# A change to a kernel

A Trainium2 kernel in raw Bass for eight cores. Each change is traced through the code before it is run; then its result is given, and at the end why.

## The inputs

From the reference program:

~~~python
D_MODEL = 1024
BATCH = 8
SEQ = 2048
DEPTH = 1
DEC_BATCH = 128
DEC_SEQ = 1
PAST_LEN = 8192
D_MIX = D_MODEL
D_REC = D_MIX // 2
N_REC_BLOCKS = 8
REC_BLOCK = D_REC // N_REC_BLOCKS
CONV_W = 4
LRU_C = 8.0
N_HEADS = 8
HEAD_DIM = 64
N_KV_HEADS = 2
GQA_GROUP = N_HEADS // N_KV_HEADS
D_ATTN = N_HEADS * HEAD_DIM
D_KV = N_KV_HEADS * HEAD_DIM
WINDOW = 128
ATTN_BLOCK = 128
D_FF = -(-8 * D_MODEL // (3 * 256)) * 256
D_IN = 2 * D_REC + D_ATTN + 2 * D_KV
IN_SPLITS = (D_REC, 2 * D_REC, 2 * D_REC + D_ATTN, 2 * D_REC + D_ATTN + D_KV)
EPS = 1e-6
def setup_inputs(seed: int = 0) -> dict:
    key = jax.random.key(seed)
    ks = jax.random.split(key, 24)
    f32 = jnp.float32
    w_buf = min(WINDOW, PAST_LEN)
    def nrm(k, shape, scale):
        return jax.random.normal(k, shape, f32) * scale
    def gain(k, shape):
        return 1.0 + 0.05 * jax.random.normal(k, shape, f32)
    a0 = jax.random.uniform(ks[14], (DEPTH, D_REC), f32, 0.9, 0.999)
    s = a0 ** (1.0 / LRU_C)
    lru_lambda = jnp.log(s) - jnp.log1p(-s)
    return {
        'x_prompt': nrm(ks[0], (BATCH, SEQ, D_MODEL), 1.0),
        'x_sample': nrm(ks[1], (DEC_BATCH, DEC_SEQ, D_MODEL), 1.0),
        'cache_k_win': nrm(ks[2], (DEPTH, DEC_BATCH, w_buf, N_KV_HEADS, HEAD_DIM), 1.0),
        'cache_v_win': nrm(ks[3], (DEPTH, DEC_BATCH, w_buf, N_KV_HEADS, HEAD_DIM), 1.0),
        'state_conv': nrm(ks[4], (DEPTH, DEC_BATCH, CONV_W - 1, D_REC), 1.0),
        'state_h': nrm(ks[5], (DEPTH, DEC_BATCH, D_REC), 0.5),
        'norm1_g': gain(ks[6], (DEPTH, D_MODEL)),
        'w_in': nrm(ks[7], (DEPTH, D_MODEL, D_IN), D_MODEL ** -0.5),
        'conv_w': nrm(ks[8], (DEPTH, CONV_W, D_REC), CONV_W ** -0.5),
        'conv_b': nrm(ks[9], (DEPTH, D_REC), 0.02),
        'gate_a_w': nrm(ks[10], (DEPTH, N_REC_BLOCKS, REC_BLOCK, REC_BLOCK), REC_BLOCK ** -0.5),
        'gate_a_b': nrm(ks[11], (DEPTH, D_REC), 0.02),
        'gate_x_w': nrm(ks[12], (DEPTH, N_REC_BLOCKS, REC_BLOCK, REC_BLOCK), REC_BLOCK ** -0.5),
        'gate_x_b': nrm(ks[13], (DEPTH, D_REC), 0.02),
        'lru_lambda': lru_lambda,
        'attn_sinks': nrm(ks[15], (DEPTH, N_HEADS), 0.5),
        'rec_norm_g': gain(ks[16], (DEPTH, D_REC)),
        'attn_norm_g': gain(ks[17], (DEPTH, D_ATTN)),
        'w_out': nrm(ks[18], (DEPTH, D_MIX, D_MODEL), D_MIX ** -0.5),
        'norm2_g': gain(ks[19], (DEPTH, D_MODEL)),
        'w_gate': nrm(ks[20], (DEPTH, D_MODEL, D_FF), D_MODEL ** -0.5),
        'w_up': nrm(ks[21], (DEPTH, D_MODEL, D_FF), D_MODEL ** -0.5),
        'w_down': nrm(ks[22], (DEPTH, D_FF, D_MODEL), D_FF ** -0.5),
        'final_norm_g': gain(ks[23], (D_MODEL,)),
    }
~~~

## The kernel

This version passes the check below. Parts that the changes do not touch are left out, as marked.

~~~python
from contextlib import ExitStack
import numpy as np
import concourse.bass as bass
import concourse.mybir as mybir
from concourse.bass_utils import run_bass_kernel_spmd
F32 = mybir.dt.float32
BF16 = mybir.dt.bfloat16
AF = mybir.ActivationFunctionType
ALU = mybir.AluOpType
AX = mybir.AxisListType
NCORES = 8
D = 1024
SEQ = 2048
NSMP = 16
DFF = 2816
NF = 22
HF = 11
EPS = 1e-6
TT = 512
NT = 4
NEG = -30000.0
SHARED = {
    "pe_smp": ("s_front", "s_z", "s_bd", "s_qt", "s_sc", "s_st", "s_pt", "s_pv", "s_gram", "s_wo"),
# ... lines 24 to 35 stand in the diff
    def __init__(self):
        self.value, self.step, self.first = {}, {}, True
    def start(self, nc, stack):
        self.nc, self.stack = nc, stack
        self.sems, self.count = {}, {}
        self.now, self.first = (-2, 0), not self.value
    def sem(self, name):
        if name not in self.sems:
            self.sems[name] = self.stack.enter_context(self.nc.semaphore("s_" + name))
        return self.sems[name]
    def done(self, name, *key, by=1):
        s = SEM_OF.get(name, name)
        self.count[s] = self.count.get(s, 0) + by
        self.value[(name, key)] = s, self.count[s]
        self.step[(name, key)] = self.now
        return self.sem(s), by
    def landed(self, name, *key):
        return self.done(name, *key, by=16)
    def after(self, name, *key):
        assert (name, key) in self.value or self.first, (name, key)
        s, value = self.value.get((name, key), (SEM_OF.get(name, name), 1))
        assert self.step.get((name, key), self.now) <= self.now, (name, key, self.step[(name, key)], self.now)
        return self.sem(s), value
# ... lines 59 to 64 left out
    def wait_ge(self, sem, value):
        if self.seen.get(sem.name, 0) < value:
            self.seen[sem.name] = value
            self.engine.wait_ge(sem, value)
class Banks:
# ... lines 70 to 74 left out
    def take(self, key, freed, among):
        i = min(range(among), key=self.since)
        assert self.since(i) <= self.tally.now, (key, self.tally.now, self.free)
        before, self.free[i] = self.free[i], freed
        self.place[key] = i
# ... lines 80 to 88 stand in the diff
          "wout": (39, 41, 51, 60), "n2": (53, 55, 57, 62), "n1": (29, 38, 48, 56), "xres": (12, 13, 14, 15)}
STARTS = {-1: {"kv": 9, "q": 10, "rg": (8, 20), "rstat": 35, "att": (12, 15, 18, 21, 24, 27, 30, 33), "tail": (37, 38, 39, 40),
               "wout": (42, 43, 44, 45), "n2": (44, 45, 46, 47), "n1": (26, 31, 36, 41)},
          0: {"kv": 0, "q": 1, "rg": (4, 18), "rstat": 33, "att": (10, 15, 20, 26, 34, 37, 40, 46), "tail": (36, 37, 45, 54),
# ... lines 93 to 98 left out
def timetable(t):
    u, plan = t + 1, []
    def task(start, stages, name, *args):
        plan.append((start, stages, name, args))
# ... lines 103 to 117 left out
    if t == -1:
        for s in range(4):
            task(s, 5, "norm", "n1", 0, s)
        task(4, 5, "norm", "sn", 0, 0)
# ... lines 122 to 138 stand in the diff
        at = STARTS[t]
        task(at["kv"], 5, "kv", u)
        for c in range(4):
            task(at["q"] + c, 2, "q", u, c)
        for pair in range(2):
# ... lines 144 to 157 left out
    for j in range(NSLOT[t]):
        side = [(name, j - start, *args) for start, stages, name, args in plan if 0 <= j - start < stages]
        ffn = [("ffn", j, t)] if 0 <= t < NT else []
# ... lines 161 to 165 left out
def emit(nc, T, places):
    done, landed, after, latest = T.done, T.landed, T.after, T.latest
    st = ExitStack()
    T.start(nc, st)
    def din(name, shape, dt=F32):
        return nc.dram_tensor(name, list(shape), dt, kind="ExternalInput").ap()
    def dout(name, shape):
        return nc.dram_tensor(name, list(shape), F32, kind="ExternalOutput").ap()
    xp_d = din("xp", [SEQ, D]); xs_d = din("xs", [NSMP, D])
# ... lines 175 to 182 stand in the diff
    ident_d = din("ident", [128, 128])
    mask_d = din("mask", [128, 2, 256])
    yp_d = dout("y_p", [SEQ, D]); ys_d = dout("y_s", [NSMP, D])
    pk_d = dout("p_k", [128, 128]); pv_d = dout("p_v", [128, 128])
# ... lines 187 to 203 stand in the diff
    GB = sb("GB", [128, 2, D])
    COLS = sb("COLS", [128, 64]); DER = sb("DER", [128, 32]); NSINK = sb("NSINK", [128, 8])
    PW = sb("PW", [128, 2])
    RES = [sb(f"RES{i}", [128, 4, D]) for i in range(2)]
# ... lines 208 to 211 left out
    FFT = sb("FFT", [128, HF * 512], BF16)
    TH = sb("TH", [128, 2, 512])
    XR = [sb(f"XR{i}", [128, 516]) for i in range(2)]
    XC = [sb(f"XC{i}", [128, 512]) for i in range(2)]
# ... lines 216 to 228 left out
    O2 = sb("O2", [128, 512], BF16)
    SM = sb("SM", [128, 96])
    XSMP = sb("XSMP", [NSMP, D])
    XTS = [sb(f"XTS{i}", [128, 8, NSMP], BF16) for i in range(2)]
    SZ = sb("SZ", [128, 560])
    FFTS = SZ[:, 0:176].bitcast(BF16).rearrange("p (f b) -> p f b", f=NF)
# ... lines 235 to 255 left out
    FB = [psum(f"FB{i}", [128, 512]) for i in range(4)]
    MB = Banks([psum(f"MB{i}", [128, 512]) for i in range(4)] + FB, places, T)
    STG = [RES[1][:, i, :] for i in range(4)]
# ... lines 259 to 262 left out
    def norm_of(kind, u, s):
        if kind in ("sn", "n2s", "fs"):
            a = {"sn": 76, "n2s": 78, "fs": 80}[kind]
            return XSMP[:, :], NSMP, a, a + 1, {"sn": None, "n2s": 0, "fs": 1}[kind]
        a = {"n1": 0, "n2": 8, "f": 16}[kind] + s
        src = XSTG[:, :] if kind == "n1" and u else RES[u % 2][:, s, :]
# ... lines 269 to 274 stand in the diff
        for t in range(-1, NT + 1):
            for n, (name, k, *args) in enumerate(timetable(t)):
                T.now = (t, n)
                if name in steps:
                    steps[name](k, *args)
    def pe_program(e):
# ... lines 281 to 287 left out
        def norm(k, kind, u, s):
            if k == 3 and kind not in ("f", "fs"):
                R = norm_of(kind, u, s)[1]
                pe.wait_ge(*after("xn", kind, u, s))
                pe.wait_ge(*after("idb"))
                ps = bf(take(("nt", kind, u, s), "xt", kind, u, s))
                x = XN[XNSLOT[(kind, u, s)]]
                for c in range(8):
                    ins = e.transpose(ps[:, c * 128:c * 128 + R], x[0:R, c * 128:(c + 1) * 128], IDB[0:R, 0:R])
# ... lines 297 to 303 stand in the diff
            ins.then_inc(*done("win", *key))
        def kv(k, u):
            if k == 0:
                pe.wait_ge(*after("xt", "n1", u, 3))
# ... lines 308 to 314 stand in the diff
                        ins = e.matmul(ps[:, i * 128:(i + 1) * 128], XT1[:, c, i * 128:(i + 1) * 128], WIN[:, V_, c, :], start=(c == 0), stop=(c == 7))
                ins.then_inc(*done("win", "v", u))
            if k == 2 and u == NT - 1:
# ... lines 318 to 321 left out
        def q(k, u, c):
            if k == 0:
                chunk(Q_ + c, ("q", u, c), "qb", u, c)
        def rg(k, u, a):
# ... lines 326 to 334 stand in the diff
                if u == 0:
                    pe.wait_ge(*after("bdx_c"))
                ps = take(("r", u, c), "tr", u, c)
                e.matmul(ps[:, :], BDA[:, c, :], XCB[c % 2][:, :], start=True, stop=True).then_inc(*done("bda", u, c))
            if k in (5, 7):
                c = a if k == 5 else b
# ... lines 341 to 349 stand in the diff
                ps = take(("gram", u), "gram", u, 3)
                for s in range(4):
# ... lines 352 to 355 left out
        def att(k, u, m):
            i, cp = m // 2, m % 2
            if k == 0:
                pe.wait_ge(*after("qb", u, 2 * cp + 1))
                pe.wait_ge(*after("kt", u))
                if u == 0:
                    pe.wait_ge(*after("l_mask"))
                    pe.wait_ge(*after("kvinit"))
                var = 1 if u == 0 and i == 0 else 0
                banks = [take(("sc", u, m, g), "exp", u, m, 2 * g + 1) for g in range(2)]
                k0 = blk(u, i) * 128
# ... lines 367 to 388 left out
        def tail(k, u, i):
            if k == 3:
                pe.wait_ge(*after("o2", u, i))
# ... lines 392 to 395 left out
        def wout(k, u, s):
            if k == 0:
                pe.wait_ge(*after("att", u, s))
                pe.wait_ge(*after("rec", u, 3))
                if u == 0:
                    pe.wait_ge(*after("woutc", 21))
                for dh in range(2):
                    ps = take(("wo", u, s, dh), "wo", u, s, dh)
                    for c in range(8):
                        x = (REC if c < 4 else ATT)[:, c % 4, s * 128:(s + 1) * 128]
                        ins = e.matmul(ps[:, :], x, WOUT[:, c, dh * 512:(dh + 1) * 512], start=(c == 0), stop=(c == 7))
                    ins.then_inc(*done("wout", u, s, dh))
        def ffn_smp(h, pair, n):
# ... lines 409 to 428 stand in the diff
                elif t or h:
                    pe.wait_ge(*(after("add", t, 0, 1, ib) if h else after("add", t - 1, 1, 1, ib)))
# ... lines 431 to 437 stand in the diff
                    ffn_smp(h, fl // 2, 2)
                return
            d = jj - 22
            if t == RT and d == 0:
# ... lines 442 to 455 stand in the diff
                ins.then_inc(*done("piece", p))
            if t == RT:
                if pc == 0:
                    take(("sd", h, dh), "s_add", h, dh)
# ... lines 460 to 466 stand in the diff
                pe.wait_ge(*after("s_ff", h, pair))
                ps = bf(take(("sft", h, pair), "s_ffts", h, pair))
                for q2 in range(2 if pair < 5 else 1):
                    ins = e.transpose(ps[:, q2 * NSMP:(q2 + 1) * NSMP], SFF[:, q2, :], IDB[0:NSMP, 0:NSMP])
                ins.then_inc(*done("s_ft", h, pair))
        def smp(_, k):
# ... lines 473 to 481 stand in the diff
                for c in range(8):
                    ins = e.matmul(ps[0:NSMP, :].rearrange("p (h j) -> p h j", h=4), XTS[0][:, c, :], WIN[:, Q_:Q_ + 4, c, :], start=(c == 0), stop=(c == 7))
# ... lines 484 to 545 left out
            if k in (25, 26, 27, 28):
                dh, n = divmod(k - 25, 2)
# ... lines 548 to 553 left out
    def act_program(e):
        T.now = (-2, 0)
        act = Waits(e)
        def norm(k, kind, u, s):
# ... lines 558 to 581 left out
        def kv(k, u):
# ... lines 583 to 594 left out
        def rg(k, u, a):
# ... lines 596 to 648 left out
        def tail(k, u, i):
# ... lines 650 to 656 left out
        def ffn(j, t):
            h, jj = divmod(j, 34)
            if jj < 22 and jj % 2:
                fl = jj // 2
                f = HF * h + fl
                act.wait_ge(*after("gate", t, f))
                if f >= 2:
                    act.wait_ge(*after("ffm", t, f - 2))
                e.activation(TH[:, f % 2, :], FB[2 * fl % 4][:, :], AF.Tanh, scale=0.5).then_inc(*done("th", t, f))
        def sffn(k, h, pair):
            n = 2 if pair < 5 else 1
            if k == 0:
                act.wait_ge(*after("s_up", h, pair))
                if h or pair:
                    act.wait_ge(*after("s_ff", *((h, pair - 1) if pair else (0, 5))))
                g = MB.of(("su", h, pair))[0:NSMP, :].rearrange("p (q g j) -> p q g j", q=2, g=2)
                e.activation(STH[:, 0:n, :], g[:, 0:n, 0, :], AF.Tanh, scale=0.5).then_inc(*done("s_fth", h, pair))
            if k == 3:
                act.wait_ge(*after("s_ft", h, pair))
# ... lines 676 to 684 stand in the diff
                act.wait_ge(*after("l_sst"))
                ps = MB.of(("s_front",))[:, 0:128].rearrange("p (g c b) -> p g c b", g=2, c=4)
                e.copy(SXR, ps[:, 0]).then_inc(*done("s_xr"))
                e.activation(SGX, ps[:, 1], AF.Gelu_apprx_tanh).then_inc(*done("s_gx"))
            if k == 2:
                act.wait_ge(*after("s_z", 0))
                e.activation(ZQ, MB.of(("s_zq",))[0:NSMP, :], AF.Identity, scale=0.125).then_inc(*done("s_zq"))
# ... lines 692 to 737 left out
    def dve_program(e):
        T.now = (-2, 0)
        dve = Waits(e)
        def norm(k, kind, u, s):
# ... lines 742 to 744 left out
            dve.wait_ge(*after("rs", kind, u, s))
            if kind in ("f", "fs"):
                dve.wait_ge(*after("l_gb"))
                e.scalar_tensor_tensor(src, src, SM[0:R, ro:ro + 1], GB[0:R, g, :], ALU.mult, ALU.mult).then_inc(*done("y", kind, u, s))
# ... lines 749 to 754 left out
            if g is None:
                e.tensor_scalar(XN[x][0:R, :], src, SM[0:R, ro:ro + 1], None, ALU.mult).then_inc(*done("xn", kind, u, s))
            else:
# ... lines 758 to 766 stand in the diff
            e.tensor_copy(BDX[:], XT2F[:, 1]).then_inc(*done("bdx_c"))
        def kv(k, u):
            if k == 1:
                dve.wait_ge(*after("win", "k", u))
                if u == 0:
                    dve.wait_ge(*after("kvinit"))
# ... lines 773 to 780 left out
        def rg(k, u, a):
            b = a + 1
            if k in (2, 3):
                c = a if k == 2 else b
                xr, xc = XR[c % 2], XC[c % 2]
# ... lines 786 to 817 left out
        def rstat(k, u):
# ... lines 819 to 823 left out
        def att(k, u, m):
# ... lines 825 to 847 left out
            if k == 6:
# ... lines 849 to 852 left out
                e.tensor_tensor(den, ps[:, :, 64], SM[:, o + 8:o + 12], ALU.add).then_inc(*done("den0", u, m))
# ... lines 854 to 856 left out
                if u or i >= 4:
                    before = (u, i - 2) if i >= 2 else (u - 1, i + 2)
                    dve.wait_ge(*after("sq", "o", *before))
                    dve.wait_ge(*after("o2", *before))
                dst = o1_of(u, i).rearrange("p (c g d) -> p g c d", c=4, g=2)[:, :, 2 * cp:2 * cp + 2, :]
# ... lines 862 to 874 stand in the diff
                    dve.wait_ge(*after("wout", u, s, dh))
                    e.scalar_tensor_tensor(x, MB.of(("wo", u, s, dh))[:, :], SM[:, 36 + s:37 + s], x, ALU.mult, ALU.add).then_inc(*done("wo", u, s, dh))
        def ffn(j, t):
            h, jj = divmod(j, 34)
            if jj <= 22 and jj >= 2 and jj % 2 == 0:
                fl = jj // 2 - 1
                f = HF * h + fl
                dve.wait_ge(*after("th", t, f))
                dve.wait_ge(*after("up", t, f))
                e.scalar_tensor_tensor(TH[:, f % 2, :], TH[:, f % 2, :], 1.0, FB[(2 * fl + 1) % 4][:, :], ALU.add, ALU.mult).then_inc(*done("thu", t, f))
                dve.wait_ge(*after("thu", t, f))
                e.scalar_tensor_tensor(FFT[:, fl * 512:(fl + 1) * 512], FB[2 * fl % 4][:, :], 0.5, TH[:, f % 2, :], ALU.mult, ALU.mult).then_inc(*done("ffm", t, f))
        def adds(k, t, h, dh):
            for s in range(4):
                x = RES[t % 2][:, s, dh * 512:(dh + 1) * 512]
                dve.wait_ge(*after("acc", t, h, dh, s))
                if h:
                    dve.wait_ge(*after("add", t, 0, dh, s))
# ... lines 893 to 899 stand in the diff
        def sffn(k, h, pair):
            n = 2 if pair < 5 else 1
            if k == 1:
                g = MB.of(("su", h, pair))[0:NSMP, :].rearrange("p (q g j) -> p q g j", q=2, g=2)
                dve.wait_ge(*after("s_fth", h, pair))
                e.scalar_tensor_tensor(STH[:, 0:n, :], STH[:, 0:n, :], 1.0, g[:, 0:n, 1, :], ALU.add, ALU.mult).then_inc(*done("s_fy", h, pair))
                dve.wait_ge(*after("s_fy", h, pair))
                if h or pair:
                    dve.wait_ge(*after("s_ft", *((h, pair - 1) if pair else (0, 5))))
                e.scalar_tensor_tensor(SFF[:, 0:n, :], g[:, 0:n, 0, :], 0.5, STH[:, 0:n, :], ALU.mult, ALU.mult).then_inc(*done("s_ff", h, pair))
        def smp(_, k):
            cols4 = lambda ap: ap.unsqueeze(2).broadcast_to([128, 4, NSMP])
            if k == 3:
                dve.wait_ge(*after("l_sst"))
                dve.wait_ge(*after("s_xr"))
                for j in range(4):
# ... lines 916 to 918 left out
                    e.tensor_tensor(STMP, src, cols4(COLS[:, j:16:4]), ALU.mult).then_inc(*done("s_cv", 2 * j))
# ... lines 920 to 985 left out
            if k in (26, 27, 28, 29):
                dh, n = divmod(k - 26, 2)
# ... lines 988 to 994 left out
        e.tensor_copy(IDB[:], IDF[:]).then_inc(*done("idb"))
        dve.wait_ge(*after("l_cols"))
        e.tensor_scalar(NSINK[:, 0:8], COLS[:, 48:56], -1.0, None, ALU.mult).then_inc(*done("nsink"))
        e.tensor_scalar(DER[:, 0:8], COLS[:, 20:28], 0.5, None, ALU.mult).then_inc(*done("der0"))
        dve.wait_ge(*after("der_l"))
        e.tensor_scalar(DER[:, 8:12], DER[:, 24:28], -4.0, None, ALU.mult).then_inc(*done("der_c", 0))
        e.tensor_scalar(DER[:, 12:16], DER[:, 24:28], -8.0, None, ALU.mult).then_inc(*done("der_c", 1))
# ... lines 1002 to 1004 left out
    def pool_program(e):
        T.now = (-2, 0)
        pool = Waits(e)
        def power(dst, src, n, scale, eps, expo, names, *key):
            e.tensor_scalar(src, src, scale, eps, ALU.mult, ALU.add).then_inc(*done(names[0], *key))
            pool.wait_ge(*after(names[0], *key))
            col = PW[0:src.shape[0], expo:expo + 1]
            e.tensor_tensor(dst, src, col if n == 1 else col.broadcast_to([src.shape[0], n]), ALU.pow).then_inc(*done(names[1], *key))
        def norm(k, kind, u, s):
# ... lines 1014 to 1017 left out
        def rg(k, u, a):
            if k in (11, 12):
# ... lines 1020 to 1022 left out
                e.tensor_tensor(TI[c % 2][:, :], TI[c % 2][:, :], TR[c % 2][:, :], ALU.mult).then_inc(*done("u", u, c))
            if k in (13, 14):
                c = a + k - 13
                pool.wait_ge(*after("hs", u, c))
                pool.wait_ge(*after("gx", u, c))
                if u:
                    pool.wait_ge(*after("wout", u - 1, 3, 1))
                e.tensor_tensor(REC[:, c, :], GX[c % 2][:, :], TI[c % 2][:, :], ALU.mult).then_inc(*done("rec", u, c))
        def rstat(k, u):
            if k == 2:
# ... lines 1033 to 1042 stand in the diff
                r = SM[:, 28 + i:29 + i]
# ... lines 1044 to 1066 stand in the diff
        e.memset(HCAR[:], 0.0).then_inc(*done("init"))
        e.memset(KT[:, 0:128], 0.0).then_inc(*done("kvinit"))
        e.memset(VTOK[:, 7, :, 0:64], 0.0).then_inc(*done("kvinit"))
# ... lines 1070 to 1110 stand in the diff
                e.dma_start(out=SMALL[:, 192:256], in_=h0t_d.rearrange("p c b -> p (c b)")).then_inc(*landed("l_sst"))
                for n in range(2):
                    e.dma_start(out=KCT[n], in_=ckt_d[:, 8 * n:8 * n + 8, :]).then_inc(*landed(f"l_kct{n}", n))
                e.dma_start(out=VC[0], in_=cvt_d[:, 0:8, :]).then_inc(*landed("l_vc0", 0))
        def copies(k):
            e.dma_start(out=scc_d, in_=sc_d[:, 1:3, :]).then_inc(*landed("o_smp", 2))
            e.dma_start(out=sk_d[:, 0:127, :], in_=ck_d[:, 1:128, :]).then_inc(*landed("o_smp", 3))
            e.dma_start(out=sv_d[:, 0:127, :], in_=cv_d[:, 1:128, :]).then_inc(*landed("o_smp", 4))
        def smp(_, k):
            if k == 4:
                sp.wait_ge(*after("s_zk"))
                e.dma_start(out=sk_d[:, 127, :], in_=ZKV[:, 0:128]).then_inc(*landed("o_smp", 0))
                e.dma_start(out=sv_d[:, 127, :], in_=ZKV[:, 128:256]).then_inc(*landed("o_smp", 1))
                e.dma_start(out=scx_d, in_=SXR).then_inc(*landed("o_scx"))
            if k == 8:
                sp.wait_ge(*after("s_sc", 0, 1))
                e.dma_start(out=VC[1], in_=cvt_d[:, 8:16, :]).then_inc(*landed("l_vc1", 1))
            if k == 12:
                sp.wait_ge(*after("s_h"))
                e.dma_start(out=sho_d, in_=SHS).then_inc(*landed("o_sh"))
        def norm(k, kind, u, s):
# ... lines 1132 to 1137 left out
        def xres(k, u, s):
            if u == 1 and s < 3:
                sp.wait_ge(*(after("s_sc", 1, 1) if s == 1 else after("s_pv")))
            elif u == 1:
                sp.wait_ge(*after("s_res", 1, 1))
                sp.wait_ge(*after("o_sh"))
                sp.wait_ge(*after("o_scx"))
            else:
                sp.wait_ge(*after(f"o_y{s}", u - 2))
            e.dma_start(out=RES[u % 2][:, s, :], in_=xp_d[u * TT + s * 128:u * TT + (s + 1) * 128, :]).then_inc(*landed(f"l_res{s}", u))
        def xstg(k, u, s):
            if s or u > 1:
                sp.wait_ge(*after("xn", "n1", *((u, s - 1) if s else (u - 1, 3))))
            if u == 2 and s == 0:
                sp.wait_ge(*after("s_pt"))
            e.dma_start(out=XSTG[:, :], in_=xp_d[u * TT + s * 128:u * TT + (s + 1) * 128, :]).then_inc(*landed("l_xstg", u, s))
        def kv(k, u):
            if k == 4 and u == NT - 1:
                sp.wait_ge(*after("kvo", 0))
                e.dma_start(out=pk_d, in_=KVOUT[:, 0, :]).then_inc(*landed("o_kv", 0))
                e.dma_start(out=pv_d, in_=KVOUT[:, 1, :]).then_inc(*landed("o_kv", 1))
        def wout(k, u, s):
            if k == 1 and u == NT - 1 and s == 3:
                sp.wait_ge(*after("hcar", u, 3))
# ... lines 1162 to 1176 stand in the diff
            e.dma_start(out=RES[0][:, s, :], in_=xp_d[s * 128:(s + 1) * 128, :]).then_inc(*landed(f"l_res{s}", 0))
# ... lines 1178 to 1185 stand in the diff
        sp.wait_ge(*after("o_kv", 3))
        sp.wait_ge(*after("o_smp", 4))
        sp.wait_ge(*after("o_scx"))
        sp.wait_ge(*after("o_sh"))
# ... lines 1190 to 1203 left out
def _host_consts():
    ident = np.eye(128, dtype=np.float32)
# ... lines 1206 to 1209 left out
    mask = np.stack([np.concatenate([prev, own], 1), np.concatenate([np.full((128, 128), NEG, np.float32), own], 1)], 1)
# ... lines 1211 to 1218 left out
def kernel(x_prompt, x_sample, cache_k_win, cache_v_win, state_conv, state_h,
# ... lines 1220 to 1224 left out
        _CACHE["nc"] = build_program()
    nc = _CACHE["nc"]
    ident, mask = _host_consts()
# ... lines 1228 to 1238 stand in the diff
        for c in range(4):
            bd[n, 0:64, c, 0:64] = w[2 * c]
            bd[n, 64:128, c, 64:128] = w[2 * c + 1]
    cols = np.zeros((128, 64), np.float32)
# ... lines 1243 to 1252 left out
    sinks = f32(attn_sinks).reshape(8)
    for cp in range(2):
        for g in range(2):
# ... lines 1256 to 1262 stand in the diff
    sc = f32(state_conv)[0]; sh = f32(state_h)[0]
    in_maps = []
    for c in range(NCORES):
# ... lines 1266 to 1279 left out
    return tuple(np.ascontiguousarray(o, dtype=np.float32) for o in out)
~~~

## The check

Each version is built for the chip and then run in the instruction-level simulator with its race detector on. The run must end, and the outputs must be finite and agree with the reference within bounds. A version can fail by a data race, a semaphore race, a deadlock, NaN or inf, wrong values, a read of memory that it has not written, or a refusal by the build. The simulator fills memory that was never written with NaN and refuses most reads of bytes that still belong to an earlier tile. The race detector takes semaphore waits and drains, with what follows from them, as order. Queue order serves between TensorE's matmuls and transposes, except in the row-tile case below; on another engine it does not order a compute instruction's write after an earlier compute instruction's read, whatever the distance. It also counts as data races, when nothing orders them, two engines on one PSUM bank and 32-partition quadrant, reads included; two matmuls from different row tiles of one tiling mode into one bank and quadrant; and two Pool instructions in which different Q7 cores both read or both write the same 16 partitions, the cores being counted from each operand's start partition. A wait on an engine's compute instruction covers its earlier compute instructions. Most reads of SBUF or PSUM bytes last written under another tensor's name are refused, padding included.

## Change 1, to the kernel above

~~~diff
--- before.py
+++ after.py
@@ -24,12 +24,12 @@
     "act_smp": ("s_xr", "s_gx", "s_zq", "s_zk", "s_qts", "s_sts", "s_s", "s_e", "s_en", "s_pts", "s_atts", "s_xcb", "s_th", "s_ea", "s_ea2", "s_be", "s_fth", "s_ffts"),
     "dve_smp": ("s_cv", "s_rb", "s_k1", "s_u1", "s_h0", "s_h", "s_u", "s_rec", "s_n", "s_sn", "s_d", "s_p", "s_pd", "s_res", "s_fy", "s_ff", "s_add", "s_gr"),
     "pool_smp": ("s_rv", "s_rs"),
-    "dve_prep": ("idb", "nsink", "der0", "der_c", "der", "bda_c", "bdx_c", "winc"),
-    "act_prep": ("der_e", "der_l", "woutc"),
-    "pool_prep": ("init", "kvinit"),
+    "dve_prep": ("idb", "nsink", "der0", "der_c", "der", "bda_c", "bdx_c"),
+    "act_prep": ("der_e", "der_l"),
+    "pool_prep": ("init", "kvinit", "woutc"),
     "dve_conv": ("halo_in", "conv", "halo"),
     "dve_attn": ("nm0", "nm", "sd", "den0", "den"),
-    "pool_root": ("rv", "rs", "av", "ap", "ratio", "gv", "gr", "gs"),
+    "pool_root": ("rv", "rs", "av", "ap", "gv", "gr", "gs"),
 }
 SEM_OF = {name: sem for sem, names in SHARED.items() for name in names}
 class Tally:
@@ -80,9 +80,13 @@
         return self.tiles[i], before
     def of(self, key):
         return self.tiles[self.place.get(key, 0)]
-XR_, GR_, Q_, K_, V_ = 0, 4, 8, 12, 13
-WIN_ORDER = (0, 1, 12, 13, 8, 9, 10, 11, 4, 5, 2, 3, 6, 7)
-WIN_SLOT = (7, 7, 8, 9, 10, 11, 12, 13, 13, 14, 15, 16, 17, 18)
+XR_, K_, V_, Q_, GR_ = (0, 1, 10, 11), 2, 3, 4, (8, 9, 12, 13)
+NLOAD = 14
+WIN_LOAD = [(4 * g, 4, 2 * k) for g in range(3) for k in range(4)] + [(12, 2, 4 * k) for k in range(2)]
+WIN_WHOLE = tuple((3, 7, 11, 13)[c // 4] for c in range(14))
+WIN_SLOT = (4, 4, 5, 5, 6, 6, 7, 7, 9, 10, 11, 12, 13, 14)
+NW = 9
+UNITS = 68
 NSLOT = {-1: 52, 0: 68, 1: 68, 2: 68, 3: 68, 4: 9}
 RT = 1
 STEADY = {"kv": 0, "q": 1, "rg": (4, 16), "rstat": 31, "att": (10, 17, 20, 27, 32, 37, 42, 46), "tail": (34, 35, 45, 54),
@@ -122,17 +126,14 @@
         for n in range(14):
             task(WIN_SLOT[n], 1, "winc", n)
         for k in range(8):
-            task(21 + 2 * k, 1, "winc", 14 + k)
+            task(16 + 2 * k, 1, "woutc", 14 + k)
         task(10, 1, "bds")
-        for q0 in range(2 * (HF + 12)):
-            task(16 + q0 // 2, 1, "cast", q0)
-        task(NSLOT[-1] - 1, 1, "lead", 0)
+        task(15, 1, "lead", 0)
         task(NSLOT[-1] - 4, 1, "lead", 1)
     if t == 0:
         for k, slot in enumerate(SMP_SLOT):
             task(slot, 1, "smp", k)
         task(N2S_SLOT, 5, "norm", "n2s", 0, 0)
-        task(20, 1, "lead", 2)
     if t == 2:
         task(20, 1, "copies")
     if u < NT:
@@ -175,8 +176,8 @@
     ck_d = din("ck", [NSMP, 128, 128]); cv_d = din("cv", [NSMP, 128, 128])
     ckt_d = din("ckt", [128, NSMP, 128]); cvt_d = din("cvt", [128, NSMP, 128])
     sct_d = din("sct", [128, 12, NSMP]); h0t_d = din("h0t", [128, 4, NSMP]); sc_d = din("sc", [NSMP, 3, 512])
-    win_d = din("w_in", [14, 128, 8, 128]); wout_d = din("w_out", [8, 128, D])
-    wgu_d = din("w_gu", [NF, 128, 2, 8, 128]); wdn_d = din("w_dn", [2, 2, 128, HF * 512])
+    win_d = din("w_in", [NLOAD, 128, 1024]); wout_d = din("w_out", [8, 128, D])
+    wf_d = din("w_ffn", [UNITS, 128, 1024])
     bd_d = din("bd", [2, 128, 4, 128])
     cols_d = din("cols", [128, 64])
     gb_d = din("gbc", [128, 2, D])
@@ -187,17 +188,14 @@
     pc_d = dout("p_conv", [128, 4, 3]); ph_d = dout("p_h", [128, 4])
     sk_d = dout("s_k", [NSMP, 128, 128]); sv_d = dout("s_v", [NSMP, 128, 128])
     scc_d = dout("s_cc", [NSMP, 2, 512]); scx_d = dout("s_cx", [128, 4, NSMP]); sho_d = dout("s_h", [128, 4, NSMP])
-    wgu_s = nc.dram_tensor("wgu_scr", [NF, 128, 2, 1024 + 32], BF16, kind="Internal").ap()
-    wd_s = nc.dram_tensor("wd_scr", [2, 2, 6, 128, 1024 + 32], BF16, kind="Internal").ap()
+    wf_s = nc.dram_tensor("wf_scr", [UNITS, 128, 1024], BF16, kind="Internal").ap()
     def sb(name, shape, dt=F32):
         return st.enter_context(nc.sbuf_tensor(name, list(shape), dt))
     def psum(name, shape, dt=F32):
         return st.enter_context(nc.psum_tensor(name, list(shape), dt))
     WIN = sb("WIN", [128, 14, 8, 128], BF16)
     WOUT = sb("WOUT", [128, 8, D], BF16)
-    NWGU, NWD = 3, 3
-    WGUB = sb("WGUB", [128, NWGU, 2048], BF16)
-    WDB = sb("WDB", [128, NWD, 1024], BF16)
+    WF = sb("WF", [128, NW, 1024], BF16)
     BDA = sb("BDA", [128, 4, 128], BF16); BDX = sb("BDX", [128, 4, 128], BF16)
     IDF = sb("IDF", [128, 128]); IDB = sb("IDB", [128, 128], BF16)
     MASK = sb("MASK", [128, 2, 256], BF16)
@@ -269,6 +267,28 @@
         return src, 128, a, a + 4, {"n1": None, "n2": 0, "f": 1}[kind]
     def o1_of(u, i):
         return O1[i][:, :] if i < 2 else TH[:, i - 2, :] if u == 0 else O1[i - 2][:, :]
+    def win_cast(n):
+        return ("winc" if n < 8 else "winca"), n
+    def unit(n):
+        t, j = divmod(n, UNITS)
+        h, jj = divmod(j, 34)
+        return (t, h, jj // 2, jj % 2, None, None) if jj < 22 else (t, h, None, None, (jj - 22) // 6, (jj - 22) % 6)
+    def width(n):
+        return 512 if unit(n)[5] == 5 else 1024
+    def unit_landed(n):
+        return (f"wf{n % NW}" if n >= UNITS else f"wfc{n % NW}"), n
+    def unit_used(n):
+        t, h, fl, gu, dh, pc = unit(n)
+        if fl is not None:
+            return ("s_up", h, fl // 2) if t == RT else (("gate", "up")[gu], t, HF * h + fl)
+        return ("acc", t, h, dh, 3) if pc == 5 and t != RT else ("piece", n)
+    def used_slot(n):
+        t, h, fl, gu, dh, pc = unit(n)
+        if fl is None or t != RT:
+            return n
+        return t * UNITS + 34 * h + min(4 * (fl // 2) + 3, 22)
+    def reload_at(g):
+        return [n + NW for n in range(max(g - 6, 0), g) if used_slot(n) == g - 1 and n + NW < NT * UNITS]
     def blk(u, i):
         return (4 * u + i) % 8
     def walk(e, steps):
@@ -297,7 +317,7 @@
                 ins.then_inc(*done("norm_t", kind, u, s))
         def chunk(ch, key, *freed):
             if key[1] == 0:
-                pe.wait_ge(*after("winc", WIN_ORDER.index(ch)))
+                pe.wait_ge(*after(*win_cast(WIN_WHOLE[ch])))
             ps = take(key, *freed)
             for c in range(8):
                 ins = e.matmul(ps[:, :], WIN[:, ch, c, :], XT1[:, c, :], start=(c == 0), stop=(c == 7))
@@ -308,7 +328,7 @@
                 chunk(K_, ("k", u), "kt", u)
             if k == 1:
                 if u == 0:
-                    pe.wait_ge(*after("winc", WIN_ORDER.index(V_)))
+                    pe.wait_ge(*after(*win_cast(WIN_WHOLE[V_])))
                 ps = take(("v", u), *(("kvo", 1) if u == NT - 1 else ("vtok", u)))
                 for i in range(4):
                     for c in range(8):
@@ -326,9 +346,9 @@
             b = a + 1
             if k == 0:
                 pe.wait_ge(*after("xt", "n1", u, 3))
-                chunk(XR_ + a, ("xr", u, a), "xr", u, a)
+                chunk(XR_[a], ("xr", u, a), "xr", u, a)
             if k == 1:
-                chunk(XR_ + b, ("xr", u, b), "xr", u, b)
+                chunk(XR_[b], ("xr", u, b), "xr", u, b)
             if k in (4, 6):
                 c = a if k == 4 else b
                 pe.wait_ge(*after("xcb", u, c))
@@ -341,9 +361,9 @@
                 ps = take(("i", u, c), "ti", u, c)
                 e.matmul(ps[:, :], BDX[:, c, :], XCB[c % 2][:, :], start=True, stop=True).then_inc(*done("bdx", u, c))
             if k == 8:
-                chunk(GR_ + a, ("gr", u, a), "gx", u, a)
+                chunk(GR_[a], ("gr", u, a), "gx", u, a)
             if k == 9:
-                chunk(GR_ + b, ("gr", u, b), "gx", u, b)
+                chunk(GR_[b], ("gr", u, b), "gx", u, b)
         def rstat(k, u):
             if k == 0:
                 pe.wait_ge(*after("rec", u, 3))
@@ -409,20 +429,24 @@
             pe.wait_ge(*after("xt", "n2s", 0, 0))
             ps = take(("su", h, pair), "s_ff", h, pair)
             for q2 in range(n):
-                w = WGUB[:, (RT * NF + HF * h + 2 * pair + q2) % NWGU, :].rearrange("p (g k j) -> p g k j", g=2, k=8)
-                for c in range(8):
-                    ins = e.matmul(ps[0:NSMP, q2 * 256:(q2 + 1) * 256].rearrange("p (g j) -> p g j", g=2), XTS[1][:, c, :], w[:, :, c, :], start=(c == 0), stop=(c == 7))
+                a = (RT * UNITS + 34 * h + 2 * (2 * pair + q2)) % NW
+                o = ps[0:NSMP, q2 * 256:(q2 + 1) * 256].rearrange("p (g j) -> p g j", g=2)
+                if a + 1 < NW:
+                    for c in range(8):
+                        ins = e.matmul(o, XTS[1][:, c, :], WF[:, a:a + 2, c * 128:(c + 1) * 128], start=(c == 0), stop=(c == 7))
+                if a + 1 == NW:
+                    for g, slot in enumerate((a, 0)):
+                        for c in range(8):
+                            ins = e.matmul(o[:, g], XTS[1][:, c, :], WF[:, slot, c * 128:(c + 1) * 128], start=(c == 0), stop=(c == 7))
             ins.then_inc(*done("s_up", h, pair))
         def ffn(j, t):
             h, jj = divmod(j, 34)
             if jj < 22:
                 fl, gu = divmod(jj, 2)
                 f = HF * h + fl
-                n = t * NF + f
                 if not jj and not h:
                     pe.wait_ge(*after("xt", "n2", t, 3))
-                if not gu:
-                    pe.wait_ge(*after(f"wgu{n % NWGU}", n))
+                pe.wait_ge(*after(*unit_landed(t * UNITS + j)))
                 ib = (2 * fl + gu) % 4
                 if fl >= 2:
                     pe.wait_ge(*after("ffm", t, f - 2))
@@ -431,7 +455,7 @@
                 elif MB.free[4 + ib]:
                     pe.wait_ge(*after(*MB.free[4 + ib]))
                 for c in range(8):
-                    w = WGUB[:, n % NWGU, (gu * 8 + c) * 128:(gu * 8 + c + 1) * 128]
+                    w = WF[:, (t * UNITS + j) % NW, c * 128:(c + 1) * 128]
                     ins = e.matmul(FB[ib][:, :], w, XT2[:, c, :], start=(c == 0), stop=(c == 7))
                 ins.then_inc(*done(("gate", "up")[gu], t, f))
                 if t == RT and gu and fl % 2:
@@ -442,14 +466,14 @@
                 ffn_smp(h, 5, 1)
             dh, pc = divmod(d, 6)
             fls = [x for x in (2 * pc, 2 * pc + 1) if x < HF]
-            p = (t * 2 + h) * 12 + d
-            pe.wait_ge(*after(f"wd{p % NWD}", p))
+            p = t * UNITS + j
+            pe.wait_ge(*after(*unit_landed(p)))
             for s in ((2, 3, 0, 1) if d == 0 else (0, 1, 2, 3)):
                 if pc == 0:
                     pe.wait_ge(*(after("add", t, h, 0, s) if dh else after("ffm", t, HF * h + (9 if s >= 2 else 10))))
                 for q2, fl in enumerate(fls):
                     pe.wait_ge(*after("ffm", t, HF * h + fl))
-                    ins = e.matmul(FB[s][:, :], FFT[:, fl * 512 + s * 128:fl * 512 + (s + 1) * 128], WDB[:, p % NWD, q2 * 512:(q2 + 1) * 512], start=(fl == 0), stop=(fl == HF - 1))
+                    ins = e.matmul(FB[s][:, :], FFT[:, fl * 512 + s * 128:fl * 512 + (s + 1) * 128], WF[:, p % NW, q2 * 512:(q2 + 1) * 512], start=(fl == 0), stop=(fl == HF - 1))
                 if pc == 5:
                     ins.then_inc(*done("acc", t, h, dh, s))
             if pc < 5 and t != RT:
@@ -460,7 +484,7 @@
                 ps = MB.of(("sd", h, dh))
                 for q2, fl in enumerate(fls):
                     pe.wait_ge(*after("s_ffts", h, fl // 2))
-                    ins = e.matmul(ps[0:NSMP, :], FFTS[:, HF * h + fl, :], WDB[:, p % NWD, q2 * 512:(q2 + 1) * 512], start=(fl == 0), stop=(fl == HF - 1))
+                    ins = e.matmul(ps[0:NSMP, :], FFTS[:, HF * h + fl, :], WF[:, p % NW, q2 * 512:(q2 + 1) * 512], start=(fl == 0), stop=(fl == HF - 1))
                 ins.then_inc(*done("piece", p))
         def sffn(k, h, pair):
             if k == 2:
@@ -473,9 +497,9 @@
             if k == 0:
                 pe.wait_ge(*after("xt", "sn", 0, 0))
                 ps = take(("s_front",), "s_gx")
-                for ch in range(8):
+                for n, ch in enumerate(XR_ + GR_):
                     for c in range(8):
-                        ins = e.matmul(ps[:, ch * NSMP:(ch + 1) * NSMP], WIN[:, ch, c, :], XTS[0][:, c, :], start=(c == 0), stop=(c == 7))
+                        ins = e.matmul(ps[:, n * NSMP:(n + 1) * NSMP], WIN[:, ch, c, :], XTS[0][:, c, :], start=(c == 0), stop=(c == 7))
                 ins.then_inc(*done("s_front"))
             if k == 1:
                 ps = take(("s_zq",), "s_zq")
@@ -676,9 +700,12 @@
                 f = HF * h + 2 * pair
                 e.copy(FFTS[:, f:f + n, :], bf(MB.of(("sft", h, pair)))[:, 0:n * NSMP].rearrange("p (q b) -> p q b", q=n)).then_inc(*done("s_ffts", h, pair))
         def winc(k, n):
-            if n >= 14:
+            if n >= 8:
                 act.wait_ge(*after(f"l_stg{n % 4}", n))
-                e.activation(WOUT[:, n - 14, :], STG[n % 4], AF.Identity, scale=COLS[:, 32 + n - 14:33 + n - 14]).then_inc(*done("woutc", n))
+                ch, w, k0 = WIN_LOAD[n]
+                for r in range(8 // w):
+                    e.activation(WIN[:, ch:ch + w, k0 + r, :], STG[n % 4][:, r * w * 128:(r + 1) * w * 128].rearrange("p (c j) -> p c j", c=w), AF.Identity,
+                                 scale=COLS[:, 40 + k0 + r:41 + k0 + r]).then_inc(*done("winca", n))
         def smp(_, k):
             if k == 1:
                 act.wait_ge(*after("s_front"))
@@ -758,9 +785,12 @@
                 dve.wait_ge(*after("l_gb"))
                 e.scalar_tensor_tensor(XN[x][0:R, :], src, SM[0:R, ro:ro + 1], GB[0:R, g, :], ALU.mult, ALU.mult).then_inc(*done("xn", kind, u, s))
         def winc(k, n):
-            if n < 14:
+            if n < 8:
                 dve.wait_ge(*after(f"l_stg{n % 4}", n))
-                e.tensor_tensor(WIN[:, WIN_ORDER[n], :, :], STG[n % 4].rearrange("p (k j) -> p k j", k=8), COLS[:, 40:48].unsqueeze(2).broadcast_to([128, 8, 128]), ALU.mult).then_inc(*done("winc", n))
+                ch, w, k0 = WIN_LOAD[n]
+                for r in range(8 // w):
+                    e.tensor_scalar(WIN[:, ch:ch + w, k0 + r, :], STG[n % 4][:, r * w * 128:(r + 1) * w * 128].rearrange("p (c j) -> p c j", c=w),
+                                    COLS[:, 40 + k0 + r:41 + k0 + r], None, ALU.mult).then_inc(*done("winc", n))
         def bds(k):
             dve.wait_ge(*after("l_bd"))
             e.tensor_copy(BDA[:], XT2F[:, 0]).then_inc(*done("bda_c"))
@@ -862,13 +892,14 @@
                 e.tensor_tensor(dst, ps[:, :, 0:64].rearrange("p (g c) d -> p g c d", g=2), den.rearrange("p (g c) -> p g c", g=2).unsqueeze(3).broadcast_to([128, 2, 2, 64]), ALU.mult).then_inc(*done("o1", u, m))
         def tail(k, u, i):
             if k == 2:
-                dve.wait_ge(*after("ratio", u, i))
+                dve.wait_ge(*after("ap", u, i))
+                dve.wait_ge(*after("gs", u))
                 if i or u:
                     dve.wait_ge(*after("o_t", *((u, i - 1) if i else (u - 1, 3))))
-                e.tensor_scalar(O2[:, :], o1_of(u, i), SM[:, 28 + i:29 + i], None, ALU.mult).then_inc(*done("o2", u, i))
+                e.tensor_scalar(O2[:, :], o1_of(u, i), SM[:, 28 + i:29 + i], SM[:, 40 + i:41 + i], ALU.mult, ALU.mult).then_inc(*done("o2", u, i))
         def wout(k, u, s):
             if k == 1:
-                dve.wait_ge(*after("gs", u))
+                dve.wait_ge(*after("gr", u))
                 dve.wait_ge(*after(f"l_res{s}", u))
                 for dh in range(2):
                     x = RES[u % 2][:, s, dh * 512:(dh + 1) * 512]
@@ -893,7 +924,7 @@
                 e.tensor_tensor(x, FB[s][:, :], x, ALU.add).then_inc(*done("add", t, h, dh, s))
             if t == RT:
                 x = XSMP[:, dh * 512:(dh + 1) * 512]
-                dve.wait_ge(*after("piece", RT * 24 + h * 12 + dh * 6 + 5))
+                dve.wait_ge(*after("piece", RT * UNITS + h * 34 + 22 + dh * 6 + 5))
                 if h:
                     dve.wait_ge(*after("s_add", 0, dh))
                 e.tensor_tensor(x, MB.of(("sd", h, dh))[0:NSMP, :], x, ALU.add).then_inc(*done("s_add", h, dh))
@@ -1033,10 +1064,11 @@
                 pool.wait_ge(*after("gram", u, 3))
                 if u:
                     pool.wait_ge(*after("wo", u - 1, 3, 1))
+                    pool.wait_ge(*after("o2", u - 1, 3))
                 e.tensor_scalar(SM[:, 32:36], SM[:, 32:36], 1.0 / 512, EPS, ALU.mult, ALU.add).then_inc(*done("gv", u))
                 pool.wait_ge(*after("gv", u))
+                e.tensor_tensor(SM[:, 40:44], SM[:, 32:36], PW[:, 1:2].broadcast_to([128, 4]), ALU.pow).then_inc(*done("gs", u))
                 e.tensor_tensor(SM[:, 36:40], SM[:, 32:36], PW[:, 0:1].broadcast_to([128, 4]), ALU.pow).then_inc(*done("gr", u))
-                e.tensor_tensor(SM[:, 40:44], SM[:, 32:36], PW[:, 1:2].broadcast_to([128, 4]), ALU.pow).then_inc(*done("gs", u))
         def tail(k, u, i):
             if k == 1:
                 pool.wait_ge(*after("sq", "o", u, i))
@@ -1044,23 +1076,27 @@
                 if u:
                     pool.wait_ge(*after("o2", u - 1, i))
                 power(r, SM[:, 24 + i:25 + i], 1, 1.0 / 512, EPS, 0, ("av", "ap"), u, i)
-                pool.wait_ge(*after("ap", u, i))
-                e.tensor_tensor(r, r, SM[:, 40 + i:41 + i], ALU.mult).then_inc(*done("ratio", u, i))
         def smp(_, k):
             if k == 24:
                 pool.wait_ge(*after("s_gr", 1))
                 power(SM[0:NSMP, 82:84], SM[0:NSMP, 82:84], 2, 1.0 / 512, EPS, 0, ("s_rv", "s_rs"))
-        def cast(k, q0):
-            if q0 == 0:
-                pool.wait_ge(*after("winc", 9))
-            h, q0 = divmod(q0, HF + 12)
-            if q0 < HF:
-                f = HF * h + q0
-                e.dma_start(out=wgu_s[f, :, :, 0:1024], in_=wgu_d[f].rearrange("p g k j -> p g (k j)")).then_inc(*landed(f"c_wgu{f}"))
-            else:
-                dh, pc = divmod(q0 - HF, 6)
-                w = 1024 if pc < 5 else 512
-                e.dma_start(out=wd_s[h, dh, pc, :, 0:w], in_=wdn_d[h, dh, :, pc * 1024:pc * 1024 + w]).then_inc(*landed(f"c_wd{h}{dh}{pc}"))
+        def woutc(k, n):
+            pool.wait_ge(*after(f"l_stg{n % 4}", n))
+            e.tensor_scalar(WOUT[:, n - 14, :], STG[n % 4], COLS[:, 32 + n - 14:33 + n - 14], None, ALU.mult).then_inc(*done("woutc", n))
+        def load(n):
+            if n >= NW:
+                pool.wait_ge(*after(*unit_used(n - NW)))
+                pool.wait_ge(*after(f"st{n % NW}", n - NW))
+            e.dma_start(out=WF[:, n % NW, 0:width(n)], in_=wf_d[n, :, 0:width(n)]).then_inc(*landed(*unit_landed(n)))
+        def lead(k, what):
+            if what == 0:
+                pool.wait_ge(*after("l_stg1", 13))
+                for n in range(NW):
+                    load(n)
+        def ffn(j, t):
+            for n in reload_at(t * UNITS + j):
+                if n < UNITS:
+                    load(n)
         e.memset(PW[:, 0:1], -0.5).then_inc(*done("pw", 0))
         e.memset(PW[:, 1:2], 0.5).then_inc(*done("pw", 1))
         e.memset(HALO[:], 0.0).then_inc(*done("init"))
@@ -1070,41 +1106,34 @@
         e.memset(VTOK[:, :, :, 64:65], 1.0).then_inc(*done("kvinit"))
         e.dma_start(out=MASK[:], in_=mask_d).then_inc(*landed("l_mask"))
         pool.wait_ge(*after("pw", 1))
-        walk(e, {"norm": norm, "rg": rg, "rstat": rstat, "tail": tail, "smp": smp, "cast": cast})
+        walk(e, {"norm": norm, "rg": rg, "rstat": rstat, "tail": tail, "smp": smp, "woutc": woutc, "lead": lead, "ffn": ffn})
     XT2F = XT2[:, :, :].rearrange("p k t -> p (k t)").bitcast(F32).rearrange("p (n c j) -> p n c j", n=4, c=4)
     def sp_program(e):
         T.now = (-2, 0)
         sp = Waits(e)
         def load_w(n):
-            e.dma_start(out=STG[n % 4], in_=(win_d[WIN_ORDER[n]].rearrange("p k j -> p (k j)") if n < 14 else wout_d[n - 14])).then_inc(*landed(f"l_stg{n % 4}", n))
-        def load_gu(n):
-            m = n - NWGU
-            if m >= 0:
-                sp.wait_ge(*(after("s_up", (m % NF) // HF, m % HF // 2) if m // NF == RT else after("up", m // NF, m % NF)))
-            sp.wait_ge(*after(f"c_wgu{n % NF}"))
-            e.dma_start(out=WGUB[:, n % NWGU, :].rearrange("p (g j) -> p g j", g=2), in_=wgu_s[n % NF, :, :, 0:1024]).then_inc(*landed(f"wgu{n % NWGU}", n))
-        def load_d(p):
-            m = p - NWD
-            th, d = divmod(p, 12)
-            dh, pc = divmod(d, 6)
-            w = 1024 if pc < 5 else 512
-            if m >= 0:
-                sp.wait_ge(*(after("acc", m // 24, m // 12 % 2, m // 6 % 2, 3) if m % 6 == 5 and m // 24 != RT else after("piece", m)))
-            sp.wait_ge(*after(f"c_wd{th % 2}{dh}{pc}"))
-            e.dma_start(out=WDB[:, p % NWD, 0:w], in_=wd_s[th % 2, dh, pc, :, 0:w]).then_inc(*landed(f"wd{p % NWD}", p))
+            e.dma_start(out=STG[n % 4], in_=(win_d[n] if n < 14 else wout_d[n - 14])).then_inc(*landed(f"l_stg{n % 4}", n))
+        def load(n):
+            sp.wait_ge(*after(*unit_used(n - NW)))
+            sp.wait_ge(*after(f"st{n % UNITS % NW}", n % UNITS))
+            if n - NW < UNITS:
+                sp.wait_ge(*after(f"st{n % NW}", n - NW))
+            e.dma_start(out=WF[:, n % NW, 0:width(n)], in_=wf_s[n % UNITS, :, 0:width(n)]).then_inc(*landed(*unit_landed(n)))
+        def store(n):
+            sp.wait_ge(*after(*unit_landed(n)))
+            e.dma_start(out=wf_s[n, :, 0:width(n)], in_=WF[:, n % NW, 0:width(n)]).then_inc(*landed(f"st{n % NW}", n))
         def winc(k, n):
+            sp.wait_ge(*after(*win_cast(n)))
+            load_w(n + 4)
+            if n == 4:
+                e.dma_start(out=XT2F[:, 0:2], in_=bd_d.rearrange("n p c j -> p n c j")).then_inc(*landed("l_bd"))
+        def woutc(k, n):
             if n + 4 < 22:
-                sp.wait_ge(*(after("winc", n) if n < 14 else after("woutc", n)))
+                sp.wait_ge(*after("woutc", n))
                 load_w(n + 4)
-            if n == 10:
+            if n == 17:
                 e.dma_start(out=GB[:], in_=gb_d).then_inc(*landed("l_gb"))
         def lead(k, what):
-            if what == 0:
-                for n in range(NWGU - 1):
-                    load_gu(n)
-            if what == 2:
-                for p in range(NWD - 1):
-                    load_d(p)
             if what == 1:
                 sp.wait_ge(*after("woutc", 21))
                 e.dma_start(out=SMALL[:, 0:192], in_=sct_d.rearrange("p j b -> p (j b)")).then_inc(*landed("l_sst"))
@@ -1162,15 +1191,12 @@
                 e.dma_start(out=pc_d, in_=HALO[:]).then_inc(*landed("o_kv", 2))
                 e.dma_start(out=ph_d, in_=HCAR[:]).then_inc(*landed("o_kv", 3))
         def ffn(j, t):
-            h, jj = divmod(j, 34)
-            if jj < 22 and jj % 2:
-                n = t * NF + HF * h + jj // 2
-                if n + NWGU - 1 < NT * NF:
-                    load_gu(n + NWGU - 1)
-            if jj >= 22:
-                p = (t * 2 + h) * 12 + jj - 22
-                if p + NWD - 1 < NT * 24:
-                    load_d(p + NWD - 1)
+            g = t * UNITS + j
+            if g < UNITS:
+                store(g)
+            for n in reload_at(g):
+                if n >= UNITS:
+                    load(n)
         e.dma_start(out=IDF[:], in_=ident_d).then_inc(*landed("l_idf"))
         e.dma_start(out=COLS[:], in_=cols_d).then_inc(*landed("l_cols"))
         for s in range(4):
@@ -1178,8 +1204,7 @@
         e.dma_start(out=XSMP[:, :], in_=xs_d).then_inc(*landed("l_xsmp"))
         for n in range(4):
             load_w(n)
-        e.dma_start(out=XT2F[:, 0:2], in_=bd_d.rearrange("n p c j -> p n c j")).then_inc(*landed("l_bd"))
-        walk(e, {"winc": winc, "lead": lead, "copies": copies, "smp": smp, "norm": norm, "xres": xres, "xstg": xstg, "kv": kv, "wout": wout, "ffn": ffn})
+        walk(e, {"winc": winc, "woutc": woutc, "lead": lead, "copies": copies, "smp": smp, "norm": norm, "xres": xres, "xstg": xstg, "kv": kv, "wout": wout, "ffn": ffn})
         for s in range(4):
             sp.wait_ge(*after(f"o_y{s}", NT - 1))
         sp.wait_ge(*after("o_ys"))
@@ -1228,11 +1253,22 @@
     perm = np.concatenate([np.arange(h * 64, (h + 1) * 64) for c in range(4) for h in (c, c + 4)])
     wi = f32(w_in)[0]
     wi = np.concatenate([wi[:, :1024], wi[:, 1024:1536][:, perm], wi[:, 1536:]], 1)
-    win_h = wi.reshape(8, 128, 14, 128).transpose(2, 1, 0, 3)
+    col = lambda c: wi[:, c * 128:(c + 1) * 128]
+    order = (0, 1, 12, 13, 8, 9, 10, 11, 4, 5, 2, 3, 6, 7)
+    win_h = np.zeros((NLOAD, 128, 1024), np.float32)
+    for n, (ch, w, k0) in enumerate(WIN_LOAD):
+        for r in range(8 // w):
+            for c in range(w):
+                win_h[n, :, (r * w + c) * 128:(r * w + c + 1) * 128] = col(order[ch + c])[(k0 + r) * 128:(k0 + r + 1) * 128]
     wo = f32(w_out)[0]
     wo = np.concatenate([wo[:512], wo[512:][perm]], 0).reshape(8, 128, D)
-    wgu = np.stack([f32(w_gate)[0], f32(w_up)[0]], 0).reshape(2, 8, 128, NF, 128).transpose(3, 2, 0, 1, 4)
-    wdn = f32(w_down)[0].reshape(2, HF, 128, 2, 512).transpose(0, 3, 2, 1, 4).reshape(2, 2, 128, HF * 512)
+    wgu = np.stack([f32(w_gate)[0], f32(w_up)[0]], 0).reshape(2, 8, 128, NF, 128).transpose(3, 0, 2, 1, 4).reshape(2, 2 * HF, 128, 1024)
+    wdn = f32(w_down)[0].reshape(2, HF, 128, 2, 512)
+    wf = np.zeros((2, 34, 128, 1024), np.float32)
+    wf[:, :22] = wgu
+    for dh in range(2):
+        for fl in range(HF):
+            wf[:, 22 + 6 * dh + fl // 2, :, (fl % 2) * 512:(fl % 2 + 1) * 512] = wdn[:, fl, :, dh]
     bd = np.zeros((2, 128, 4, 128), np.float32)
     for n, g in enumerate((gate_a_w, gate_x_w)):
         w = f32(g)[0]
@@ -1256,7 +1292,7 @@
             for cc in range(2):
                 cols[:, 48 + 4 * cp + 2 * g + cc] = sinks[2 * cp + cc + 4 * g]
     gbc = np.ascontiguousarray(np.stack([np.broadcast_to(f32(g).reshape(1, D), (128, D)) for g in (norm2_g, final_norm_g)], 1))
-    shared = {"w_in": win_h, "w_out": wo, "w_gu": wgu, "w_dn": wdn, "bd": bd, "cols": cols, "gbc": gbc, "ident": ident, "mask": mask}
+    shared = {"w_in": win_h, "w_out": wo, "w_ffn": wf.reshape(UNITS, 128, 1024), "bd": bd, "cols": cols, "gbc": gbc, "ident": ident, "mask": mask}
     shared = {k: np.ascontiguousarray(v) for k, v in shared.items()}
     xp = f32(x_prompt); xs = f32(x_sample)[:, 0, :]
     ck = f32(cache_k_win)[0].reshape(128, 128, 128); cv = f32(cache_v_win)[0].reshape(128, 128, 128)
~~~

### Trace

1. Hunks in order.
- SHARED: `winc` leaves dve_prep, `woutc` moves to pool_prep, `ratio` goes.
- Constants: new WIN chunk order, `WIN_LOAD`, `WIN_WHOLE`, NW=9, UNITS=68.
- Timetable: `winc` 0..13, `woutc` 14..21 at slots 16..30, `lead` 0 at 15, casts gone.
- DRAM: `w_in`, `w_ffn`, scratch `wf_s`. SBUF: WGUB and WDB become WF.
- Helpers: unit, landed, used, reload.
- PE: chunk waits, gate/up, down and sample matmuls read WF; s_front order.
- ACT: casts WIN loads 8..13. DVE: casts loads 0..7.
- DVE tail: two scalars; wout waits `gr`; `piece` index.
- Pool: gs before gr, an `o2` wait, `woutc`, cast DMAs into WF.
- SP: stores to `wf_s`, reloads, moved `l_bd` and `l_gb`.
- Host: packing.

2. Space. WGUB was 3*2048*2 = 12288 bytes and WDB 3*1024*2 = 6144, together 18432. WF is 9*1024*2 = 18432. No growth.

3. Chunk order. The host has `order = (0, 1, 12, 13, 8, 9, 10, 11, 4, 5, 2, 3, 6, 7)`. Position 2 is K (12), 3 is V (13), 4..7 are Q (8..11). XR_ = (0,1,10,11) gives columns 0,1,2,3; GR_ = (8,9,12,13) gives 4,5,6,7. In s_front, `enumerate(XR_ + GR_)` keeps PSUM columns n*16, so the ACT view `(g c b)` still finds XR, then GR.

4. WIN packing. Load 0 is (0,4,0): two r values, four chunks, blocks `r * w + c`. Load 5 is (4,4,2), k rows 2 and 3. Load 13 is (12,2,4): r 0..3, rows 4..7, two chunks. Each fills 8*128 = 1024 columns. The casts read the same blocks and scale by COLS 40+k0+r, the row's gain. Values agree.

5. Is a partly cast chunk readable? `then_inc(*done("winc", n))` sits in the r loop, so each trip increments and the recorded value is the last. Loads 0..7 give counts 2..16 on s_winc; winca gives 2,4,6,8,12,16. PE waits `WIN_WHOLE`: chunk 0 on winc 3 (value 8), chunk 4 on winc 7 (16), chunk 8 on winca 11 (8), chunk 12 on winca 13 (16). Each semaphore has one engine. Slots: rg at 8 against load 3 at 5; q at 10 against load 7 at 7; second rg at 20 against load 11 at 12; GR_[2] at 28 against load 13 at 14. Each producer's step precedes its wait. The sample matmuls at t=0 follow those waits on PE.

6. STG reuse. SP waits `after(*win_cast(n))` before `load_w(n + 4)`, so winc 13 issues load 17, and woutc 14..17 issue 18..21. `lead` 1 waits woutc 21, which covers Pool's earlier reads. One load is in flight per `l_stg` semaphore.

7. Does Pool read COLS before it landed? Pool's `woutc` waits only `l_stg` in its body. Load 14 is issued by SP after SP waited on winc 0, a DVE instruction behind `dve.wait_ge(*after("l_cols"))`. The order follows by that chain; it serves ACT's first load 8 as well. Operands are SBUF with a [128,1] fp32 scalar, so the Trainium skill's ban on PSUM for GpSimd is not touched. All operands start at partition 0, so each Q7 core keeps its own partitions.

8. Moved DMAs. `l_bd` is issued at winc 4 (slot 6) and read by bds at slot 10 after its wait. `l_gb` goes out at woutc 17 (slot 22); DVE waits `l_gb` in the norm, and n2 starts at 44.

9. FFN units. Host wgu transposed to (f, gate/up, p, k, j) and reshaped puts f = 11h+fl at row 2fl+gu; wdn goes to 22+6dh+fl//2 with half fl%2. PE reads slot (t*68+j)%9 in the same layout. Unit 27 (pc=5) is 512 wide and `fls` is then one item, so no unwritten half is read, in SBUF or in `wf_s`.

10. First round. `lead` loads 0..8 onto wfc0..8; only GpSimd casts in a DMA, by the Trainium skill's DMA page, and these are on Pool. At g=1, reload_at gives unit 9: Pool waits `("gate",0,0)` and st0 of unit 0, which SP issued at g=0 after unit 0 landed. Middle: g=31 gives unit 39 after piece 30 and st3. Last cast: unit 67 at g=59, after unit 58. WAR against PE and against the store's read are both closed.

11. Later rounds. Unit 68 at g=60: SP waits unit 59's use, st0 for unit 0's scratch, and, because 59 < 68, st5 for unit 59's store (68%9 = 5). Unit 77 replaces unit 68; 68 is not below 68, so only PE's use matters. Can two stores share a count? Store n+9 follows load n+9, which waited for store n to land. Unit 271 is the last; the bound 272 stops there.

12. Sample round, t=1. Units 4p..4p+3 are used at jj 4p+3, where `ffn_smp` reads them; units 20 and 21 at jj 22. reload_at(g) searches g-6..g-1: jj 23 finds 20, 21 and 22, so none is skipped. Unit 4p+9 is issued at 4p+4, before its need. `s_up` comes after gate and up on PE, so waiting on it covers those reads. `piece` is incremented for every down unit in this round, and DVE's index 68+34h+22+6dh+5 is pc=5's n.

13. Sample matmul wrap. h=0, pair 0: a = 68%9 = 5, WF[:, 5:7]. q2=1: a = 7, slots 7,8. Pair 1: a = 0. When a = 8 (pair 3, q2=1: 68+14 = 82, minus 81, is 1; pair 5: 88%9 = 7; h=1, pair 0, q2=1: 104%9 = 5; pair 2, q2=1: 112%9 = 4; pair 1, q2=1: 108%9 = 0; pair 2, q2=0: 110%9 = 2; h=0, pair 2, q2=1: 78%9 = 6; h=0, pair 4, q2=1: 86%9 = 5; h=1, pair 4, q2=0: 118%9 = 1; h=0, pair 5 as above), both branches are exhaustive anyway: a+1<9 or a+1==9 with slots 8 and 0. Does the second start spoil the first sum? By the PSUM page, start clears bits, not data, and each group has ended.

14. Tail. DVE reads SM 28+i after `ap` and SM 40+i after `gs`. Pool overwrites 40:44 for u only after the new `o2` (u-1,3) wait; 28+i after `o2` (u-1,i). rstat's k=2 at 37 (t=-1), 35 (t=0) and 33 (steady) precedes tail's k=2 at 39, 38 and 36. wout reads 36+s after `gr`, now the later instruction. The product equals the old ratio.

15. Deadlock? SP now blocks on landed units and Pool on PE's uses. Each reload waits on steps up to g-1, each store on a load at an earlier step, so the waits follow the timetable order and no cycle forms.

16. Forecast. No fault is found. The riskiest access is the slot overwrite in WF under both PE and the store; `unit_used(n - NW)` together with the `st` waits closes it. Unprinted lines that might still name old keys leave a remainder. The version should pass.

Verdict before the run: it passes the check (chance of passing: 86 in 100).

### Result

The version passed the check.

## Why change 1 passed

A near version deadlocked:

~~~text
DeadlockException: Deadlock detected!
simulate(): machine quiescent with 5 timeline(s) still parked — deadlock:
  Core 0: ACT waits for PE, PE waits for ACT.
  Core 0: ACT is stuck at I-5396 (EventSemaphore, just before kernel.py:625): s_win (Sem105) is 0 and must be >= 1. PE I-102 (Matmult, kernel.py:322) would add 1, but comes 9 instructions after I-93, where PE is stuck; 56 more instructions would add to it.
  Core 0: PE is stuck at I-93 (EventSemaphore, just before kernel.py:322): s_winc (Sem104) is 8 and must be >= 22. ACT I-5399 (Activation, kernel.py:706) would add 1, but comes 3 instructions after I-5396, where ACT is stuck; 23 more instructions would add to it.
[cut]
~~~

From that version to this one:

~~~diff
--- before.py
+++ after.py
@@ -268,4 +268,6 @@
     def o1_of(u, i):
         return O1[i][:, :] if i < 2 else TH[:, i - 2, :] if u == 0 else O1[i - 2][:, :]
+    def win_cast(n):
+        return ("winc" if n < 8 else "winca"), n
     def unit(n):
         t, j = divmod(n, UNITS)
@@ -316,6 +318,5 @@
         def chunk(ch, key, *freed):
             if key[1] == 0:
-                pe.wait_ge(*after("winc", WIN_WHOLE[ch] - 1))
-                pe.wait_ge(*after("winc", WIN_WHOLE[ch]))
+                pe.wait_ge(*after(*win_cast(WIN_WHOLE[ch])))
             ps = take(key, *freed)
             for c in range(8):
@@ -328,5 +329,5 @@
             if k == 1:
                 if u == 0:
-                    pe.wait_ge(*after("winc", WIN_WHOLE[V_]))
+                    pe.wait_ge(*after(*win_cast(WIN_WHOLE[V_])))
                 ps = take(("v", u), *(("kvo", 1) if u == NT - 1 else ("vtok", u)))
                 for i in range(4):
@@ -705,5 +706,5 @@
                 for r in range(8 // w):
                     e.activation(WIN[:, ch:ch + w, k0 + r, :], STG[n % 4][:, r * w * 128:(r + 1) * w * 128].rearrange("p (c j) -> p c j", c=w), AF.Identity,
-                                 scale=COLS[:, 40 + k0 + r:41 + k0 + r]).then_inc(*done("winc", n))
+                                 scale=COLS[:, 40 + k0 + r:41 + k0 + r]).then_inc(*done("winca", n))
         def smp(_, k):
             if k == 1:
@@ -1123,5 +1124,5 @@
             e.dma_start(out=wf_s[n, :, 0:width(n)], in_=WF[:, n % NW, 0:width(n)]).then_inc(*landed(f"st{n % NW}", n))
         def winc(k, n):
-            sp.wait_ge(*after("winc", n))
+            sp.wait_ge(*after(*win_cast(n)))
             load_w(n + 4)
             if n == 4:
~~~

The fragile place is the weight cast, now shared by two engines: DVE casts loads 0 to 7 and ACT loads 8 to 13. `done` gives each semaphore one running count, in the order the programs are emitted. A wait for less than the final count is therefore sound by itself only while one engine owns the count. That rule comes from the code.

`return ("winc" if n < 8 else "winca"), n` keeps it: `s_winc` reaches 16 from DVE alone, and `s_winca` 16 from ACT alone. The wait for load 3 is then 8.

The near version had both engines use `done("winc", n)`. Its value 22 fits ACT numbered first: ACT's loads take 1 to 16, so load 2, `WIN_WHOLE[ch] - 1` for chunk 0, ends at 16 + 6 = 22. The message shows `s_winc` at 8, the eight DVE increments of loads 0 to 3. The 24 increments left (one plus 23) are ACT's 16 and DVE's 8.

PE waits for 22. ACT, before its first cast, waits for `s_win`, which PE raises only after I-93. SP likely stalls too: `after("winc", 0)` would need 18, so load 4 never starts; the cut message does not show it.

On a chip. No chip run of this version is shown, and a pass in the simulator leaves that open.

The trace in hindsight. The forecast was right. Step 5 decided it: "Each semaphore has one engine" with both counts ending at 16 is what the near version lacked. It did not say that a shared count would follow emission order.

Step 13 is false where it says "When a = 8 (pair 3, q2=1: 68+14 = 82, minus 81, is 1; ...": none of the listed cases gives 8. The true cases are h=0, pair 3, q2=0 (80 % 9 = 8) and h=1, pair 3, q2=1 (116 % 9 = 8). The conclusion stands, since the `a + 1 == NW` branch reads slots 8 and 0.

The pass settles, in the simulator, step 16's doubt about unprinted lines naming old keys and step 15's ordering argument.

To carry over. When work that signals one counted semaphore is split between engines and no other wait or drain orders their increments, check that each engine has its own semaphore, or that every wait on the shared one is for the final count, and look for a consumer that the other engine waits on first.
